# Regrouping the first feed-forward's down projection into four groups, with its block ring, block semaphore counts and first-block timing adjusted to match

A Trainium2 kernel in raw Bass, reviewed for correctness before it was run.

## The reference

~~~python
import math
import jax
import jax.numpy as jnp
from jax import lax
import numpy as np
import jax, jax.numpy as jnp
D_MODEL = 1024
BATCH = 1
SEQ = 1024
DEPTH = 1
MIX_WIDTH = D_MODEL
PLE_DIM = 256
DA_WIDTH = MIX_WIDTH // 2
DA_HEADS = 4
DA_V_DIM = DA_WIDTH // DA_HEADS
DA_HEAD_DIM = DA_V_DIM // 2
ROT_DIM = DA_HEAD_DIM // 4
ROPE_THETA = 500000.0
Q_BLOCK = 128
HG_WIDTH = MIX_WIDTH - DA_WIDTH
HG_HEADS = 4
HG_KEY_DIM = HG_WIDTH // HG_HEADS
HG_VAL_DIM = HG_WIDTH // HG_HEADS
CHUNK = 64
D_FF = 2816
CONV_WIDTH = 3
EPS = 1e-6
IN_SPLIT_SIZES = (
    DA_HEADS * 2 * DA_HEAD_DIM,
    DA_HEADS * 2 * DA_HEAD_DIM,
    DA_HEADS * DA_V_DIM,
    HG_HEADS * HG_KEY_DIM,
    HG_HEADS * HG_KEY_DIM,
    HG_HEADS * HG_KEY_DIM,
    HG_HEADS * HG_VAL_DIM,
    HG_HEADS * HG_VAL_DIM,
)
IN_COLS = sum(IN_SPLIT_SIZES)
IN_SPLIT_POINTS = tuple(int(c) for c in np.cumsum(IN_SPLIT_SIZES)[:-1])
def rmsnorm(x, g, eps=EPS):
    xf = x.astype(jnp.float32)
    y = xf * lax.rsqrt(jnp.mean(xf * xf, axis=-1, keepdims=True) + eps)
    return (y * g.astype(jnp.float32)).astype(x.dtype)
def partial_rotary(t, positions):
    half = ROT_DIM // 2
    inv_freq = ROPE_THETA ** (-jnp.arange(half, dtype=jnp.float32) / half)
    ang = positions.astype(jnp.float32)[..., None] * inv_freq
    cos = jnp.cos(ang)[:, :, None, None, :]
    sin = jnp.sin(ang)[:, :, None, None, :]
    tr = t[..., :ROT_DIM].astype(jnp.float32)
    x1, x2 = tr[..., :half], tr[..., half:]
    rot = jnp.concatenate([x1 * cos - x2 * sin, x2 * cos + x1 * sin], axis=-1)
    return jnp.concatenate([rot.astype(t.dtype), t[..., ROT_DIM:]], axis=-1)
def diff_attention(q, k, v, lam_q1, lam_k1, lam_q2, lam_k2, subln_g, lambda_init):
    B, S = q.shape[0], q.shape[1]
    f32 = jnp.float32
    lam = (jnp.exp(jnp.sum(lam_q1.astype(f32) * lam_k1.astype(f32)))
           - jnp.exp(jnp.sum(lam_q2.astype(f32) * lam_k2.astype(f32))) + lambda_init)
    scale = DA_HEAD_DIM ** -0.5
    qb = (q * scale).reshape(B, S // Q_BLOCK, Q_BLOCK, DA_HEADS, 2, DA_HEAD_DIM)
    qb = qb.transpose(1, 0, 2, 3, 4, 5)
    def block(qblk):
        s = jnp.einsum('bqhmd,bkhmd->bhmqk', qblk, k, preferred_element_type=f32)
        a = jax.nn.softmax(s, axis=-1)
        w = a[:, :, 0] - lam * a[:, :, 1]
        return jnp.einsum('bhqk,bkhe->bqhe', w.astype(v.dtype), v)
    o = lax.map(block, qb)
    o = o.transpose(1, 0, 2, 3, 4).reshape(B, S, DA_HEADS, DA_V_DIM)
    o = rmsnorm(o, subln_g) * (1.0 - lambda_init)
    return o.reshape(B, S, DA_HEADS * DA_V_DIM)
def _to_chunks(t):
    z, b, s, h, e = t.shape
    return t.reshape(z, b, s // CHUNK, CHUNK, h, e).transpose(2, 0, 1, 4, 3, 5)
def hgrn2_bidirectional(q, zf, zb, v, g, lb_gamma, norm_g, layer):
    B, S = q.shape[0], q.shape[1]
    f32 = jnp.float32
    H, dk, dv = HG_HEADS, HG_KEY_DIM, HG_VAL_DIM
    lb_all = jnp.cumsum(jax.nn.softmax(lb_gamma.astype(f32), axis=1), axis=1)
    lb = lb_all[:, layer].reshape(2, 1, 1, H, dk)
    q4 = q.reshape(B, S, H, dk).astype(f32)
    v4 = v.reshape(B, S, H, dv).astype(f32)
    z = jnp.stack([zf.reshape(B, S, H, dk), zb.reshape(B, S, H, dk)[:, ::-1]], 0).astype(f32)
    log_f = jnp.log(lb + (1.0 - lb) * jax.nn.sigmoid(z))
    k_in = (1.0 - lb) * jax.nn.sigmoid(-z)
    qd = jnp.stack([q4, q4[:, ::-1]], 0)
    vd = jnp.stack([v4, v4[:, ::-1]], 0)
    xs = (_to_chunks(qd), _to_chunks(k_in), _to_chunks(vd), _to_chunks(log_f))
    tri = jnp.tril(jnp.ones((CHUNK, CHUNK), dtype=bool))[:, :, None]
    def step(state, inp):
        qc, kc, vc, gc = inp
        bcum = jnp.cumsum(gc, axis=-2)
        b_last = bcum[..., -1:, :]
        o_inter = jnp.einsum('zbhtk,zbhkv->zbhtv', qc * jnp.exp(bcum), state)
        diff = bcum[..., :, None, :] - bcum[..., None, :, :]
        decay = jnp.exp(jnp.where(tri, diff, -jnp.inf))
        attn = jnp.einsum('zbhtk,zbhtsk->zbhts', qc, decay * kc[..., None, :, :])
        o_intra = jnp.einsum('zbhts,zbhsv->zbhtv', attn, vc)
        k_dec = kc * jnp.exp(b_last - bcum)
        new_state = (jnp.exp(b_last[..., 0, :])[..., None] * state
                     + jnp.einsum('zbhsk,zbhsv->zbhkv', k_dec, vc))
        return new_state, o_inter + o_intra
    state0 = jnp.zeros((2, B, H, dk, dv), f32)
    _, ys = lax.scan(step, state0, xs)
    ys = ys.transpose(1, 2, 0, 4, 3, 5).reshape(2, B, S, H, dv)
    o = ys[0] + ys[1][:, ::-1]
    o = rmsnorm(o, norm_g) * jax.nn.silu(g.reshape(B, S, H, dv).astype(f32))
    return o.reshape(B, S, H * dv).astype(q.dtype)
def conv_glu(h, w_gate, w_up, conv_w, conv_b, w_down):
    S = h.shape[1]
    a = h @ w_gate
    u = h @ w_up
    pad = CONV_WIDTH // 2
    ap = jnp.pad(a, ((0, 0), (pad, pad), (0, 0)))
    c = conv_b
    for j in range(CONV_WIDTH):
        c = c + ap[:, j:j + S] * conv_w[j]
    return (jax.nn.gelu(c, approximate=False) * u) @ w_down
def first_inputs(seed: int = 0) -> dict:
    key = jax.random.key(seed)
    ks = jax.random.split(key, 24)
    f32 = jnp.float32
    def nrm(k, shape, scale):
        return jax.random.normal(k, shape, f32) * scale
    def gain(k, shape):
        return 1.0 + 0.05 * jax.random.normal(k, shape, f32)
    x = nrm(ks[0], (BATCH, SEQ, D_MODEL), 1.0)
    p = nrm(ks[1], (DEPTH, BATCH, SEQ, PLE_DIM), 1.0)
    offsets = jax.random.randint(ks[2], (BATCH, 1), 0, 1024, dtype=jnp.int32)
    positions = offsets + jnp.arange(SEQ, dtype=jnp.int32)[None, :]
    return {
        "x": x,
        "p": p,
        "positions": positions,
        "norm_mix_g": gain(ks[3], (DEPTH, D_MODEL)),
        "w_in": nrm(ks[4], (DEPTH, D_MODEL, IN_COLS), D_MODEL ** -0.5),
        "lam_q1": nrm(ks[5], (DEPTH, DA_HEAD_DIM), 0.1),
        "lam_k1": nrm(ks[6], (DEPTH, DA_HEAD_DIM), 0.1),
        "lam_q2": nrm(ks[7], (DEPTH, DA_HEAD_DIM), 0.1),
        "lam_k2": nrm(ks[8], (DEPTH, DA_HEAD_DIM), 0.1),
        "da_subln_g": gain(ks[9], (DEPTH, DA_V_DIM)),
        "hg_lb_gamma": gain(ks[10], (2, DEPTH + 1, HG_HEADS * HG_KEY_DIM)),
        "hg_norm_g": gain(ks[11], (DEPTH, HG_VAL_DIM)),
        "w_out": nrm(ks[12], (DEPTH, MIX_WIDTH, D_MODEL), MIX_WIDTH ** -0.5),
        "norm_ffn_g": gain(ks[13], (DEPTH, D_MODEL)),
        "w_ffn_gate": nrm(ks[14], (DEPTH, D_MODEL, D_FF), D_MODEL ** -0.5),
        "w_ffn_up": nrm(ks[15], (DEPTH, D_MODEL, D_FF), D_MODEL ** -0.5),
        "ffn_conv_w": nrm(ks[16], (DEPTH, CONV_WIDTH, D_FF), CONV_WIDTH ** -0.5),
        "ffn_conv_b": nrm(ks[17], (DEPTH, D_FF), 0.02),
        "w_ffn_down": nrm(ks[18], (DEPTH, D_FF, D_MODEL), D_FF ** -0.5),
        "norm_ple_g": gain(ks[19], (DEPTH, D_MODEL)),
        "w_ple": nrm(ks[20], (DEPTH, PLE_DIM, D_MODEL), PLE_DIM ** -0.5),
        "w_ple_gate": nrm(ks[21], (DEPTH, D_MODEL, D_MODEL), D_MODEL ** -0.5),
        "final_norm_g": gain(ks[22], (D_MODEL,)),
    }
def first_block(x, p, positions, norm_mix_g, w_in, lam_q1, lam_k1, lam_q2, lam_k2,
              da_subln_g, hg_lb_gamma, hg_norm_g, w_out, norm_ffn_g, w_ffn_gate,
              w_ffn_up, ffn_conv_w, ffn_conv_b, w_ffn_down, norm_ple_g, w_ple,
              w_ple_gate, final_norm_g):
    B, S = x.shape[0], x.shape[1]
    for i in range(DEPTH):
        h = rmsnorm(x, norm_mix_g[i])
        proj = h @ w_in[i]
        da_q, da_k, da_v, hg_q, hg_zf, hg_zb, hg_v, hg_g = jnp.split(proj, IN_SPLIT_POINTS, axis=-1)
        da_q = partial_rotary(da_q.reshape(B, S, DA_HEADS, 2, DA_HEAD_DIM), positions)
        da_k = partial_rotary(da_k.reshape(B, S, DA_HEADS, 2, DA_HEAD_DIM), positions)
        da_v = da_v.reshape(B, S, DA_HEADS, DA_V_DIM)
        lambda_init = 0.8 - 0.6 * math.exp(-0.3 * i)
        o_da = diff_attention(da_q, da_k, da_v, lam_q1[i], lam_k1[i], lam_q2[i], lam_k2[i],
                              da_subln_g[i], lambda_init)
        o_hg = hgrn2_bidirectional(hg_q, hg_zf, hg_zb, hg_v, hg_g, hg_lb_gamma, hg_norm_g[i], i)
        x = x + jnp.concatenate([o_da, o_hg], axis=-1) @ w_out[i]
        x = x + conv_glu(rmsnorm(x, norm_ffn_g[i]), w_ffn_gate[i], w_ffn_up[i],
                         ffn_conv_w[i], ffn_conv_b[i], w_ffn_down[i])
        gate = jax.nn.sigmoid(rmsnorm(x, norm_ple_g[i]) @ w_ple_gate[i])
        x = x + (p[i] @ w_ple[i]) * gate
    return rmsnorm(x, final_norm_g)
HEAD_DIM = 64
CONV_HEADS = 4
ATTN_HEADS = 8
SGU_HEADS = 4
CONV_W = CONV_HEADS * HEAD_DIM
ATTN_W = ATTN_HEADS * HEAD_DIM
SGU_W = SGU_HEADS * HEAD_DIM
D_MIX = CONV_W + ATTN_W + SGU_W
D_IN_PROJ = 3 * CONV_W + 3 * ATTN_W + 2 * SGU_W
CHUNK_2 = 128
D_FF_2 = 4 * D_MODEL
def rms_norm(x, g):
    xf = x.astype(jnp.float32)
    y = xf * lax.rsqrt(jnp.mean(xf * xf, axis=-1, keepdims=True) + EPS)
    return (y * g.astype(jnp.float32)).astype(x.dtype)
def short_conv(x, w):
    s = x.shape[1]
    xp = jnp.pad(x, ((0, 0), (CONV_WIDTH - 1, 0), (0, 0)))
    out = w[0] * xp[:, 0:s]
    for j in range(1, CONV_WIDTH):
        out = out + w[j] * xp[:, j:j + s]
    return out
def stick_breaking_attention(q, k, v):
    s_len = q.shape[1]
    scale = HEAD_DIM ** -0.5
    outs = []
    for qb in range(s_len // Q_BLOCK):
        start = qb * Q_BLOCK
        end = start + Q_BLOCK
        qi = q[:, start:end].astype(jnp.float32)
        kj = k[:, :end].astype(jnp.float32)
        vj = v[:, :end].astype(jnp.float32)
        z = jnp.einsum('bqhd,bkhd->bhqk', qi, kj) * scale
        t_pos = start + jnp.arange(Q_BLOCK)[:, None]
        s_pos = jnp.arange(end)[None, :]
        causal = s_pos < t_pos
        log_beta = jax.nn.log_sigmoid(z)
        log_rem = jnp.where(causal, jax.nn.log_sigmoid(-z), 0.0)
        suffix = lax.cumsum(log_rem, axis=3, reverse=True) - log_rem
        weights = jnp.where(causal, jnp.exp(log_beta + suffix), 0.0)
        o = jnp.einsum('bhqk,bkhd->bqhd', weights, vj)
        outs.append(o.astype(v.dtype))
    return jnp.concatenate(outs, axis=1)
def spatial_gating(u, v, g_v, w_s, b_s):
    bsz, s_len, _ = u.shape
    v = v.reshape(bsz, s_len, SGU_HEADS, HEAD_DIM)
    v = rms_norm(v, g_v.reshape(SGU_HEADS, HEAD_DIM))
    v = v.reshape(bsz, s_len // CHUNK_2, CHUNK_2, SGU_HEADS, HEAD_DIM)
    mask = jnp.tril(jnp.ones((CHUNK_2, CHUNK_2), dtype=w_s.dtype))
    w = w_s * mask
    sv = jnp.einsum('gts,bcsge->bctge', w, v) + b_s.T[:, :, None]
    return u * sv.reshape(bsz, s_len, SGU_W)
def second_inputs(seed: int = 0) -> dict:
    key = jax.random.key(seed)
    ks = jax.random.split(key, 17)
    def nrm(k, shape, scale):
        return jax.random.normal(k, shape, jnp.float32) * scale
    def gain(k, shape):
        return 1.0 + 0.05 * jax.random.normal(k, shape, jnp.float32)
    return {
        "x": nrm(ks[0], (BATCH, SEQ, D_MODEL), 1.0),
        "p": nrm(ks[1], (DEPTH, BATCH, SEQ, PLE_DIM), 1.0),
        "norm1_g": gain(ks[2], (DEPTH, D_MODEL)),
        "w_in": nrm(ks[3], (DEPTH, D_MODEL, D_IN_PROJ), D_MODEL ** -0.5),
        "conv_w": nrm(ks[4], (DEPTH, CONV_WIDTH, CONV_W), CONV_WIDTH ** -0.5),
        "q_norm_g": gain(ks[5], (DEPTH, HEAD_DIM)),
        "k_norm_g": gain(ks[6], (DEPTH, HEAD_DIM)),
        "sgu_norm_g": gain(ks[7], (DEPTH, SGU_W)),
        "sgu_w": nrm(ks[8], (DEPTH, SGU_HEADS, CHUNK_2, CHUNK_2), CHUNK_2 ** -0.5),
        "sgu_b": gain(ks[9], (DEPTH, SGU_HEADS, CHUNK_2)),
        "w_out": nrm(ks[10], (DEPTH, D_MIX, D_MODEL), D_MIX ** -0.5),
        "norm2_g": gain(ks[11], (DEPTH, D_MODEL)),
        "w_ff1": nrm(ks[12], (DEPTH, D_MODEL, D_FF_2), D_MODEL ** -0.5),
        "w_ff2": nrm(ks[13], (DEPTH, D_FF_2, D_MODEL), D_FF_2 ** -0.5),
        "norm3_g": gain(ks[14], (DEPTH, D_MODEL)),
        "w_ple_gate": nrm(ks[15], (DEPTH, D_MODEL, D_MODEL), D_MODEL ** -0.5),
        "w_ple_proj": nrm(ks[16], (DEPTH, PLE_DIM, D_MODEL), PLE_DIM ** -0.5),
    }
def second_block(x, p, norm1_g, w_in, conv_w, q_norm_g, k_norm_g, sgu_norm_g, sgu_w, sgu_b,
              w_out, norm2_g, w_ff1, w_ff2, norm3_g, w_ple_gate, w_ple_proj):
    bsz, s_len, _ = x.shape
    split_idx = list(np.cumsum([CONV_W, CONV_W, CONV_W, ATTN_W, ATTN_W, ATTN_W, SGU_W]))
    h = x
    for i in range(DEPTH):
        hn = rms_norm(h, norm1_g[i])
        proj = hn @ w_in[i]
        a_b, a_c, a_h, q, k, v, c_u, c_v = jnp.split(proj, split_idx, axis=-1)
        y_a = a_b * short_conv(a_c * a_h, conv_w[i])
        q = rms_norm(q.reshape(bsz, s_len, ATTN_HEADS, HEAD_DIM), q_norm_g[i])
        k = rms_norm(k.reshape(bsz, s_len, ATTN_HEADS, HEAD_DIM), k_norm_g[i])
        v = v.reshape(bsz, s_len, ATTN_HEADS, HEAD_DIM)
        y_b = stick_breaking_attention(q, k, v).reshape(bsz, s_len, ATTN_W)
        y_c = spatial_gating(jax.nn.gelu(c_u, approximate=False),
                             jax.nn.gelu(c_v, approximate=False),
                             sgu_norm_g[i], sgu_w[i], sgu_b[i])
        h = h + jnp.concatenate([y_a, y_b, y_c], axis=-1) @ w_out[i]
        f = jnp.square(jax.nn.relu(rms_norm(h, norm2_g[i]) @ w_ff1[i]))
        h = h + f @ w_ff2[i]
        gate = jax.nn.sigmoid(rms_norm(h, norm3_g[i]) @ w_ple_gate[i])
        h = h + gate * (p[i] @ w_ple_proj[i])
    return h
def setup_inputs(seed=0):
    out = dict(first_inputs(seed))
    for name, value in second_inputs(seed + 1).items():
        if name != "x":
            out[name + "_2"] = value
    return out
def reference(
    x, p, positions, norm_mix_g, w_in, lam_q1, lam_k1, lam_q2, lam_k2, da_subln_g, hg_lb_gamma,
    hg_norm_g, w_out, norm_ffn_g, w_ffn_gate, w_ffn_up, ffn_conv_w, ffn_conv_b, w_ffn_down,
    norm_ple_g, w_ple, w_ple_gate, final_norm_g, p_2, norm1_g_2, w_in_2, conv_w_2, q_norm_g_2,
    k_norm_g_2, sgu_norm_g_2, sgu_w_2, sgu_b_2, w_out_2, norm2_g_2, w_ff1_2, w_ff2_2, norm3_g_2,
    w_ple_gate_2, w_ple_proj_2,
):
    x = first_block(
        x, p, positions, norm_mix_g, w_in, lam_q1, lam_k1, lam_q2, lam_k2, da_subln_g,
        hg_lb_gamma, hg_norm_g, w_out, norm_ffn_g, w_ffn_gate, w_ffn_up, ffn_conv_w, ffn_conv_b,
        w_ffn_down, norm_ple_g, w_ple, w_ple_gate, final_norm_g,
    )
    return second_block(
        x, p_2, norm1_g_2, w_in_2, conv_w_2, q_norm_g_2, k_norm_g_2, sgu_norm_g_2, sgu_w_2,
        sgu_b_2, w_out_2, norm2_g_2, w_ff1_2, w_ff2_2, norm3_g_2, w_ple_gate_2, w_ple_proj_2,
    )
_drawn_inputs = setup_inputs
def setup_inputs(seed=0):
    import zlib
    import numpy as np
    out = dict(_drawn_inputs(seed))
    spreads = {}
    factors = {'lam_q1': 64.0,
     'hg_lb_gamma': 3.104,
     'ffn_conv_b': 5.149,
     'norm_ple_g': 6.537,
     'q_norm_g_2': 5.144,
     'k_norm_g_2': 7.132,
     'sgu_norm_g_2': 6.376,
     'sgu_b_2': 4.696,
     'norm3_g_2': 36.358}
    for name, (base, spread) in spreads.items():
        noise = np.random.default_rng([zlib.crc32(name.encode()), seed]).standard_normal(out[name].shape)
        drawn = base * np.exp(spread * noise) if base else spread * noise
        out[name] = jnp.asarray(drawn.astype(out[name].dtype))
    for name, factor in factors.items():
        out[name] = (out[name] * factor).astype(out[name].dtype)
    return out
~~~

## The kernel before

This version passed the check below.

Parts that the change does not touch are left out, as marked.

~~~python
import itertools
from contextlib import ExitStack
import numpy as np
import concourse.bass as bass
from concourse import mybir
F32 = mybir.dt.float32
F32R = mybir.dt.float32r
I32 = mybir.dt.int32
ALU = mybir.AluOpType
ACT = mybir.ActivationFunctionType
AX_X = mybir.AxisListType.X
P = 128
T = 1024
HALF = 512
KT = 8
FT = 22
FT2 = 32
PT = 2
NE = 2
HEADS = 4
LEVELS = 7
EPS = 1e-6
SBUF_BASE = 16512
LAMBDA_INIT = 0.2
TWO_PI = 2.0 * np.pi
VEC = {}
_at = 0
for _name, _n in (("norm_mix", 8), ("norm_ffn", 8), ("norm_ple", 8), ("final", 8), ("norm1", 8),
                  ("norm2", 8), ("norm3", 8), ("conv_w0", FT), ("conv_w1", FT), ("conv_w2", FT),
                  ("conv_b", FT), ("conv2_w0", 2), ("conv2_w1", 2), ("conv2_w2", 2), ("qn", 1),
                  ("kn", 1), ("sgu_g", 2), ("subln", 1), ("hgn", 1), ("gamma0", 8), ("gamma1", 8),
                  ("lam", 4)):
    VEC[_name] = _at
    _at += _n
NVEC = _at
DER = {}
# ... lines 37 to 41 left out
NDER = _at
U_DA = 0
U_HG = U_DA + 3 * HEADS
U_OUT = U_HG + 5 * HEADS
U_OUTH = U_OUT + KT
U_PLE = U_OUTH + KT
U_SB = U_PLE + KT
U_CV = U_SB + 3 * HEADS
U_SV = U_CV + 3
U_CV1 = U_SV + 2
U_SU = U_CV1 + 3
U_OUT2 = U_SU + 2
U_PLE2 = U_OUT2 + KT
U_END = U_PLE2 + KT
N_MIX = 0
N_DA = 1
N_HG = N_DA + HEADS
N_FFN = N_HG + HEADS
N_PLE = N_FFN + 1
N_FIN = N_PLE + 1
N_1 = N_FIN + 1
N_QK = N_1 + 1
N_SG = N_QK + HEADS
N_2 = N_SG + 1
N_3 = N_2 + 1
SPREAD = tuple(range(N_DA, N_HG + HEADS - 1))
SPREAD_QK = tuple(range(N_QK + 1, N_QK + HEADS))
def bc_no(n):
    return n + 1 - len([m for m in SPREAD + SPREAD_QK if m <= n])
F_MIX = 0
F_MIX2 = F_MIX + KT
Q_MIX, Q_FFN, Q_PLE, Q_1, Q_2, Q_3 = range(0, 6 * KT, KT)
H_MIX, H_PLE, H_1, H_3 = range(0, 4 * KT, KT)
E_A22, E_S1, E_S3, E_A11, E_S2, E_A12, E_S4 = range(7)
B_OF = ("T4", "T1", "T3", "B11", "T2", "B21", "B22")
BANK = (0, 1, 2, 3, 4, 3, 4)
BANK_FIRST = (0, 4, 1, 6, 5, 6, 5)
COMB = {"T4": 0, "T1": 1, "T3": 2, "T2": 3}
KORD = (0, 4, 1, 5, 2, 6, 3, 7)
KFIN = (4, 5, 6, 7, 0, 1, 2, 3)
DORD = (E_A22, E_A11, E_S1, E_A12, E_S3, E_S2, E_S4)
SUMS = (E_S1, E_S3, E_S2, E_S4)
HIDDEN = ("T4", "T1", "T3", "T2", "B11", "B21", "B22")
KPAIR = KT // 2
SQ_POOL = (0, 6)
T_USED = (3, 6, 8, 10)
class Plan:
    def __init__(self, turn, n_pairs, depths, prior, order, late_order, switch):
        self.turn, self.n_pairs = turn, n_pairs
# ... lines 91 to 96 left out
        self.mid0 = prior.mid0 + prior.n_mids if prior else 0
        self.block0 = prior.block0 + 7 * len(prior.groups) if prior else 0
        self.kinds = [("pair", q, i) for q in range(n_pairs) for i in range(7)]
        self.kinds += [("emb", 0, 0), ("emb", 0, 1)]
# ... lines 101 to 141 left out
            self.load_end[jj, i] += 1
            self.load_no[kind] = self.load_end[jj, i]
        for q in range(n_pairs):
            for i in range(4):
                load(0, i, ("pair", q, i))
        for h in range(2):
            load(0, 2 + h, ("emb", 0, h))
        for ms in self.groups:
            for jj, m in enumerate(ms):
                for i in range(4):
                    load(jj, i, ("down", m, i))
        for h in range(2):
            load(0, 2 + h, ("emb", 1, h))
        self.add0 = prior.add_end if prior else 0
        self.add_end = self.add0 + 28 * len(self.groups)
    def place(self, e):
        return self.slot[e - self.entry0]
    def entry(self, q, i):
        return self.entry0 + self.index["pair", q, i]
    def down_entry(self, m, i):
        return self.entry0 + self.index["down", m, i]
    def emb_entry(self, v, h):
        return self.entry0 + self.index["emb", v, h]
    def done(self, q, i):
        return self.full["pair", q, i]
    def bank_done(self, g, at_, c):
        return self.full["bank", g, DORD[at_], c]
    def added(self, g, at_, c):
        return self.add0 + 28 * g + 4 * at_ + c + 1
    def bank(self, g, at_, c):
        return 4 * ((g + at_ + 1) % 2) + c
    def emb_bank(self, e):
        if e < KT:
            return e % 3
        return (((2, 3, 0), (4, 5, 6))[self.turn])[(e - KT) % 3]
    def emb_done(self, v, h):
        return 2 * KT * self.turn + KT * v + 4 * h + 4
FF1 = Plan(0, FT, (2, 2, 2, 2, 3), None, (1, 3, 0, 2), (1, 3, 2, 0), 18)
FF2 = Plan(1, FT2 // 2, (2,) * 8, FF1, (0, 2, 1, 3), (0, 1, 2, 3), 13)
MAGIC = 1.5 * 2.0**23
_c2 = np.floor((TWO_PI - 6.28125) * 2.0**20) / 2.0**20
TURN = (6.28125, float(_c2), float(np.float32(TWO_PI - 6.28125 - _c2)))
def half_no(u, hf):
    return 2 * u + hf + 1
SEGS = [seg for j in range(KT) for seg in
        ([(j, HALF * (j // 4), P * (j % 4 + 1), True)] + ([(j, 0, HALF, False)] if j >= 4 else []))]
NSEG = len(SEGS)
def filling(u0, n, slots, nk=KT, first=0, end=None):
    steps = [(u, hf, k) for u in range(u0, u0 + n) for hf in range(2) for k in range(nk)][first:end]
    return [steps[i * len(steps) // slots:(i + 1) * len(steps) // slots] for i in range(slots)]
def finished(slot, nk=KT):
    return [(u, hf) for u, hf, k in slot if k == nk - 1]
def da_fill(h):
    return (U_DA + 3 * h + 4, 3) if h + 1 < HEADS else (U_HG + 1, 2)
def da_slots(h):
    if h + 1 < HEADS:
        return filling(*da_fill(h), 3 * KT + 3)
    steps = filling(*da_fill(h), 1)[0]
    return [[steps.pop(0) for _ in range(n)] for n in (1, 1, 0) + (1, 2, 1) * (KT - 1) + (1, 1, 0)]
def da_calm(u):
    h, n = divmod(u - U_DA - 6, 3)
    if h + 1 < HEADS:
        return KT * h + (3, 6, 8)[n], KT * h + (4, 7, 9)[n]
    return ((KT * h + 5, KT * h + 6), (KT * h + 8, KT * h + 8))[n]
def hg_fill(h):
    return (U_HG + 5 * (h + 1), 3)
def hg_slots(h):
    steps = filling(*hg_fill(h), 1)[0]
    counts = (5, 6, 3, 3, 2, 3, 2, 4, 2, 1, 2, 1, 2, 3, 2, 2, 2, 3)
    slots = [[steps.pop(0) for _ in range(n)] for n in counts]
    return slots
def out_fill():
    steps = filling(U_OUT, KT, 1, HEADS, 0, 51)[0]
    counts = (2, 5, 4, 3, 3, 3, 3, 3, 3, 3, 3, 3, 2, 3, 2, 2, 2, 2)
    return [[steps.pop(0) for _ in range(n)] for n in counts]
# ... lines 217 to 229 left out
S_SUM = 13
def bass_two_blocks(nc, io):
    ctx = ExitStack()
    with ctx:
# ... lines 234 to 236 left out
        def sem(name):
            return ctx.enter_context(nc.semaphore(name))
        KB = 1024
# ... lines 240 to 249 left out
        TMP = 188 * KB
# ... lines 251 to 254 left out
        CST = TMP + 8256 + 8192
# ... lines 256 to 258 left out
        VEC_END = CST + 928 + (4 * NVEC + 31) // 32 * 32
        der = at("der", NDER, VEC_END)
        SM_END = VEC_END + (4 * NDER + 31) // 32 * 32
# ... lines 262 to 339 left out
        gb = at("gb", (2, P), S0 + 34 * KB)
        gmask = at("gmask", P, S0 + 35 * KB)
        p_raw = [at(f"p_raw{k}", T, S0 + o * KB) for k, o in enumerate((32, 56))]
        e_hi = at("e_hi", (PT, T), S0 + 40 * KB, F32R)
        e_lo_ = [at(f"e_lo_{k}", T, S0 + o * KB, F32R) for k, o in enumerate((32, 56))]
        emb = [at(f"emb{k}", T, S0 + 4 * k * KB) for k in range(KT)]
        fsq = at("fsq", (2, T), S0 + 40 * KB)
        rstd_f = at("rstd_f", T, S0 + 60 * KB)
        fsq2 = at("fsq2", (2, T), S0 + 8 * KB)
        fss = at("fss", (2, T), S0 + 48 * KB)
        class Operands:
            def __init__(self, name, places, squares, ring_at, stage_at, raw_at, sum_at):
                self.comb = [[at(f"{name}_comb{n}{j}", (4, HALF), pl[n] * KB, F32R) for n in range(2)]
                             for j, pl in enumerate(places)]
                self.stage = [at(f"{name}_stage{j}", (4, HALF), pl[1] * KB) for j, pl in enumerate(places)]
                self.lower = [[at(f"{name}_lower{n}{j}", T, pl[2 + n] * KB, F32R) for n in range(2)]
                              for j, pl in enumerate(places)]
                self.first = [[at(f"{name}_first{n}{j}", HALF, pl[4 + n] * KB, F32R) for n in range(2)]
                              for j, pl in enumerate(places)]
                self.square = [at(f"{name}_square{t}", T, squares[t] * KB) for t in range(2)]
                self.ring = [[at(f"{name}_ring{n}{r}", (3, HALF), o[n] * KB, F32R) for n in range(2)]
                             for r, o in enumerate(ring_at)]
                self.wait_ = [at(f"{name}_wait{r}", (3, HALF), o * KB) for r, o in enumerate(stage_at)]
                self.raw = [quarter] + [[at(f"{name}_raw{jj}{i}", HALF, o * KB)[:, :] for i, o in enumerate(os)]
                                        for jj, os in enumerate(raw_at)]
                self.sums = [asum, chunk] + [at(f"{name}_sum{jj}", HALF, o * KB) for jj, o in enumerate(sum_at)]
            def block(self, name, j, low):
                if name == "B11":
                    return self.first[j][low][:, :]
                if name in ("B21", "B22"):
                    c = HALF * (name == "B22")
                    return self.lower[j][low][:, c:c + HALF]
                return self.comb[j][low][:, COMB[name], :]
        quarter = [w_raw[:, i // 2, i % 2 * HALF:(i % 2 + 1) * HALF] for i in range(4)]
        chunk = at("chunk", HALF, TMP + 8256 + 2048)
        asum = at("asum", HALF, TMP + 8256)
        of1 = Operands("fa", ((0, 8, 32, 36, 40, 42), (120, 24, 64, 44, 84, 86), (48, 104, 16, 92, 20, 22),
                              (56, 96, 76, 68, 72, 74)), (112, 116), ((24, 48), (0, 8), (56, 16)), (-7, 32),
                       ((80, 82, 88, 90), (40, 42, 44, 46)), (84,))
        of2 = Operands("fb", ((0, 8, 16, 20, 24, 26), (28, 36, 44, 48, 52, 54), (56, 96, 72, 76, 64, 66),
                              (104, 120, 80, 84, 68, 70)), (88, 92), ((28, 36), (0, 8), (56, 44)), (-7, 16),
                       ((88, 90, 92, 94),), ())
        hbuf = at("hbuf", (2, T), -15 * KB)
        hcomb = at("hcomb", (4, HALF), 112 * KB)
        late_sq = [of1.square, of2.square]
        pad = at("pad", 1032, TMP)
        uv = at("uv", (2, HALF), TMP + 4128)
        uv_row = uv[:, :, :].rearrange("p a b -> p (a b)")
        def ring(tile, r):
            return tile[:, r // 2, r % 2 * HALF:(r % 2 + 1) * HALF]
        ps = ctx.enter_context(nc.psum_tensor("ps", [P, 8, HALF], F32))
        def banks(a, n=2):
            return ps[:, a:a + n, :].rearrange("p a b -> p (a b)")
        gate_row, conv, upper = banks(5), banks(5), ps[:, 7, :]
        x_back = nc.dram_tensor("x_back", (P, KT, T), F32, kind="Internal").ap()
        qk_factors = nc.dram_tensor("qk_factors", (HEADS - 1, 4, 4, T // 4), F32, kind="Internal").ap()
        hidden = [nc.dram_tensor(f"hidden{ff.turn}", (ff.n_mids, P, 7, HALF), F32, kind="Internal").ap()
                  for ff in (FF1, FF2)]
        factors = nc.dram_tensor("factors", (len(SPREAD), KT, P), F32, kind="Internal").ap()
        rope = nc.dram_tensor("rope", (3, 8, T), F32, kind="Internal").ap()
        vec_in = sem("vec_in")
        param_in = sem("param_in")
        w_in = [sem(f"w_in{s}") for s in range(2)]
        w_hi_done = sem("w_hi_done")
        w_split = sem("w_split")
        acc_full = sem("acc_full")
        acc_free = sem("acc_free")
        x_in = [sem(f"x_in{k}") for k in range(KT)]
        x_out = sem("x_out")
        out_done = sem("out_done")
        h_hi = sem("h_hi")
        h_lo = sem("h_lo")
        sq_ready = sem("sq_ready")
        ss_ready = sem("ss_ready")
        ss_zero = sem("ss_zero")
# ... lines 415 to 537 left out
        def _(sp_):
# ... lines 539 to 612 left out
            def load_quarter(ff, name, q, i):
# ... lines 614 to 619 left out
                elif i == 1:
                    sp_.wait_ge(s_ready, ff.sum_no["pair", q - 1, E_S4])
                    if q == 1:
                        sp_.wait_ge(e_lo, ff.entry(0, E_A12) + 1)
                elif i == 2:
                    sp_.wait_ge(e_lo, ff.entry(q - 1, E_S3) + 1)
# ... lines 626 to 634 left out
            for k in range(2 * KT):
# ... lines 636 to 644 left out
                if k == 4:
                    load_quarter(FF1, "w_gu", 0, 3)
                    load_quarter(FF1, "w_gu", 0, 1)
            def load_down(ff, of, name, m, i):
                g, jj = ff.group_of[m], ff.depth_of[m]
# ... lines 650 to 679 left out
            def load_block(ff, of, n):
# ... lines 681 to 685 left out
                if n >= 2:
                    sp_.wait_ge(block_lo, ff.block0 + n - 1)
                elif n:
                    sp_.wait_ge(f_full, ff.done(ff.n_pairs - 1, E_S4))
# ... lines 690 to 710 left out
            def feed_forward_weights(ff, of, first, second, p_name, emb_name, u0):
# ... lines 712 to 746 left out
                for u in range(u0, u0 + 2):
                    sp_.wait_ge(e_lo, (ff.emb_entry(1, 1) if u > u0 else ff.down_entry(ff.groups[-1][-1], E_S4)) + 1)
                    sp_.dma_start(w_raw[:, u % 2, :], io[emb_name][NE + u - u0]).then_inc(w_in[u % 2], 16)
            feed_forward_weights(FF1, of1, "w_gu", "w_dn", "p", "w_ple", U_PLE)
            weights("w_ple", U_PLE, KT, first=1, skip=NE)
            def spread_qk_factors(p):
# ... lines 753 to 772 left out
        def _(pool):
# ... lines 774 to 837 left out
            def feed_forward(ff, of, q1, u0):
# ... lines 839 to 849 left out
                for q in range(ff.n_pairs):
# ... lines 851 to 855 left out
                    elif ff.turn:
                        pool.wait_ge(e_lo, FF1.down_entry(FF1.groups[-1][0], E_S4) + 1)
                    tt(asum[:, :], quarter[2], quarter[3], ALU.add).then_inc(s_ready, 1)
                    if q or ff.turn:
# ... lines 860 to 869 left out
                    if q:
                        low(ff, ff.entry(q, E_A12), quarter[1])
                    loaded(kind, 1)
                    pool.wait_ge(e_lo, ff.entry(q, E_S2) + 1)
                    tt(asum[:, :], quarter[1], asum[:, :], ALU.subtract).then_inc(s_ready, 1)
                    if q == 0:
                        low(ff, ff.entry(q, E_A12), quarter[1])
                    low(ff, ff.entry(q, E_S4), asum[:, :])
                low(ff, ff.emb_entry(0, 0), quarter[2])
# ... lines 879 to 881 left out
                def down_low(m, i):
                    jj = ff.depth_of[m]
                    src = {E_A22: of.raw[jj][3], E_S3: of.raw[jj][2], E_A11: of.raw[jj][0],
                           E_A12: of.raw[jj][1]}.get(i, of.sums[jj][:, :])
                    low(ff, ff.down_entry(m, i), src)
                def combine(m, i):
# ... lines 888 to 909 left out
                for ms in ff.groups:
                    for lows_of, sums_of in ((E_A22, E_S1), (E_A11, E_S3), (E_S1, E_S2), (E_A12, None),
                                             (E_S3, None), (E_S2, E_S4), (E_S4, None)):
                        for m in ms:
# ... lines 914 to 925 left out
            split(U_OUT, KT, (HALF, HALF))
            lows_and_sums(FF1, U_OUTH, HALF, Q_FFN)
            feed_forward(FF1, of1, Q_PLE, U_PLE)
            split(U_PLE + 2, U_SB - U_PLE)
            split_ahead(U_SB + 2)
# ... lines 931 to 937 left out
        def _(pe):
# ... lines 939 to 1073 left out
            def downward(ff, of, g, at_):
                i = DORD[at_]
                n = 7 * g + at_
                ms = ff.groups[g]
                pe.wait_ge(block_lo, ff.block0 + n + 1)
                if n == 0:
                    pe.wait_ge(hid_ready, 22 + 2 * ff.n_pairs if ff.turn else ff.n_pairs)
# ... lines 1081 to 1345 left out
            for u in range(U_OUTH + 1, U_OUTH + KT):
                for hf in range(2):
                    for k in range(HEADS):
                        gated_half(u, hf, k)
            feed_forward(FF1, of1, U_OUTH + KT - 1, N_FFN, Q_FFN + KT)
            def embedding(n, q0, h0, u0, turn):
                pe.wait_ge(e_out, 2 * KT * turn + KT + 6)
# ... lines 1353 to 1538 left out
        def _(dve):
# ... lines 1540 to 1970 left out
            def add_down(ff, g, at_):
                i = DORD[at_]
                for c in range(4):
                    n = ff.added(g, at_, c)
                    row, hf = {E_S1: (c + KPAIR, 1), E_A12: (c, 0), E_S4: (c, 1)}.get(i, (c + KPAIR, 0))
                    dst = x[:, row, hf * HALF:(hf + 1) * HALF]
                    dve.wait_ge(f_full, ff.bank_done(g, at_, c))
# ... lines 1978 to 1982 left out
                    else:
                        tt(dst, ps[:, ff.bank(g, at_, c), :], dst, ALU.add).then_inc(x_add, 1)
            def block_low(ff, of, n):
                g = n // 7
                if g < len(ff.groups):
                    d = len(ff.groups[g])
                    hi, lo = of.ring[n % 3]
                    dve.wait_ge(block_hi, ff.block0 + n + 1)
                    tt(lo[:, 0:d, :], of.wait_[n % 2][:, 0:d, :], hi[:, 0:d, :].bitcast(F32),
                       ALU.subtract).then_inc(block_lo, 1)
# ... lines 1993 to 1997 left out
            def downs(ff, of, h, gain):
# ... lines 1999 to 2003 left out
                for g in range(len(ff.groups)):
                    for at_ in range(7):
# ... lines 2006 to 2014 left out
                        add_down(ff, g, at_)
                        block_low(ff, of, 7 * g + at_ + 3)
                for k in KFIN:
                    low(k)
# ... lines 2019 to 2032 left out
                tt(uv[:, 0, :], ps[:, bk[E_S2], :], uv[:, 0, :], ALU.add).then_inc(f_read, 1)
                dve.wait_ge(f_read, n + 1)
                tt(between, ps[:, bk[E_S3], :], uv[:, 0, :], ALU.add).then_inc(f_read, 1)
                dve.wait_ge(f_read, n + 2)
                tt(first, ps[:, bk[E_A22], :], between, ALU.add).then_inc(f_read, 1)
                tt(second, between, ps[:, bk[E_S1], :], ALU.subtract).then_inc(f_read, 1)
                tt(uv[:, 1, :], uv[:, 0, :], ps[:, bk[E_S1], :], ALU.subtract).then_inc(f_read, 1)
                dve.wait_ge(f_read, n + 5)
            nc.vector.memset(ss[:, :], 0.0).then_inc(ss_zero, 1)
            for n in range(KT):
                k = KORD[n]
                dve.wait_ge(acc_free, half_no(U_OUT + n, 1))
                add_to_x(U_OUTH + n, k, xpart[n], 2 * (n % 2))
                dve.wait_ge(acc_free, half_no(U_OUTH + n, 1))
                if n % 2:
                    staged(of1, n // 2, "norm_ffn")
                elif n:
                    lows(of1, 0, n // 2 - 1, "norm_ffn")
            lows(of1, 0, KPAIR - 1, "norm_ffn")
            for jj in (2, 3):
                lower_low(of1, 0, jj, "norm_ffn")
            late_sums(0, Q_FFN, 0, 5)
            for at_ in (0, T + 1):
                step(nc.vector.memset(pad[:, at_:at_ + 1], 0.0))
            def gated_tile(q):
                n = 7 * q
                bk = BANK if q else BANK_FIRST
                gate = pad[:, 1:T + 1]
                left, right = pad[:, 1:HALF + 1], pad[:, HALF + 1:T + 1]
                if q == 0:
                    lower_row(FF1, q, right, left, right)
                    late_sums(0, Q_FFN, 5, KT)
                    row_inverse(N_FFN, 1.0 / T)
                    dve.wait_ge(rstd_ready, 2)
                    step(tt(gate, gate, rstd[:, :], ALU.mult))
                else:
                    lower_row(FF1, q, right, gate_row[:, 0:HALF], gate_row[:, HALF:T])
                    if q + 1 == FF1.n_pairs:
                        block_low(FF1, of1, 0)
                    tt(gate, gate_row, rstd[:, :], ALU.mult).then_inc(gated, 1)
                dve.wait_ge(f_full, FF1.done(q, E_A12))
                tt(uv[:, 0, :], ps[:, bk[E_A12], :], rstd[:, 0:HALF], ALU.mult).then_inc(f_read, 1)
                dve.wait_ge(f_full, FF1.done(q, E_S4))
                tt(upper if q else uv[:, 1, :], ps[:, bk[E_S4], :], uv[:, 1, :], ALU.add).then_inc(f_read, 1)
                dve.wait_ge(f_read, n + 7)
                ins = tt(uv[:, 1, :], upper if q else uv[:, 1, :], rstd[:, HALF:T], ALU.mult)
                if q:
                    step(ins)
                else:
                    ins.then_inc(gated, 1)
                dve.wait_ge(tap_first, q + 1)
                step(stt(conv, gate, col("conv_w1", q), conv, ALU.mult, ALU.add))
                stt(conv, pad[:, 2:T + 2], col("conv_w2", q), conv, ALU.mult, ALU.add).then_inc(conv_done, 1)
                if q in (2, 4, 6, 8):
                    differences(slice(q // 2 - 1, q // 2))
                dve.wait_ge(act_done, q + 1)
                if q > 1:
                    dve.wait_ge(hid_out, 48 * (q // 2))
                tt(hbuf[:, q % 2, :], conv, uv_row, ALU.mult).then_inc(hid_ready, 1)
                dve.wait_ge(hid_ready, q + 1)
                if q % 2:
                    hidden_sums(q // 2)
            for q in range(FF1.n_pairs):
                gated_tile(q)
            block_low(FF1, of1, 1)
            block_low(FF1, of1, 2)
            downs(FF1, of1, H_PLE, "norm_ple")
            row_inverse(N_PLE, 1.0 / T)
            def final_low(k):
                dve.wait_ge(h_hi, H_1 + k + 1)
                stt(a_lo[:, k, :], x[:, k, :], dcol("fin_n1", k), a_hi[:, k, :].bitcast(F32), ALU.mult,
                    ALU.subtract).then_inc(h_lo, 1)
            def add_squares(k):
                dve.wait_ge(sq_ready, Q_1 + k + 1)
                tt(fss[:, :, :], fss[:, :, :], (fsq, fsq2)[k == KT - 2][:, :, :], ALU.add).then_inc(ss_ready, 1)
                dve.wait_ge(ss_ready, Q_1 + k + 1)
            def embedding(u0, turn, rs):
                if turn == 0:
                    step(nc.vector.memset(fss[:, :, :], 0.0))
                dve.wait_ge(rstd_ready, rs)
                dve.wait_ge(ss_ready, Q_PLE + KT if turn == 0 else Q_3 + KT)
                dve.wait_ge(e_out, 2 * KT * (turn + 1))
                for k in range(KT):
                    if turn == 0 and k == KT - 1:
                        for j in range(5):
                            final_low(j)
                    leave(u0 + k, pad_a[:, 0, :], 0, 2 if k == 1 else 0)
                    if turn == 0 and k == KT - 1:
                        final_low(5)
                    elif turn == 0 and 0 < k < KT - 2:
                        add_squares(k - 1)
                    for hf in range(2):
                        c = slice(hf * HALF, (hf + 1) * HALF)
                        dve.wait_ge(pg_sig, 2 * (KT * turn + k) + hf + 1)
                        ins = tt(c_buf[:, c], emb[k][:, c], pad_a[:, 0, c], ALU.mult)
                        if hf == 0:
                            ins.then_inc(dve_step, 1)
                            steps[0] += 1
                        else:
                            step(ins)
                    tt(x[:, k, :], x[:, k, :], c_buf[:, :], ALU.add).then_inc(x_done, 1)
                    dve.wait_ge(x_done, KT * turn + k + 1)
# ... lines 2135 to 2263 left out
            def squared_tiles(q):
                n = FF1.n_pairs + 2 * q
                f = 7 * (FF2.pair0 + q)
                bk = BANK if q else BANK_FIRST
# ... lines 2268 to 2272 left out
                else:
                    lower_row(FF2, q, right, gate_row[:, 0:HALF], gate_row[:, HALF:T])
                    if q + 1 == FF2.n_pairs:
                        block_low(FF2, of2, 0)
                stt(pad[:, 0:T], gate_row if q else pad[:, 0:T], 0.0, rstd[:, :], ALU.max, ALU.mult).then_inc(hid_ready, 1)
                dve.wait_ge(f_full, FF2.done(q, E_A12))
                stt(uv[:, 0, :], ps[:, bk[E_A12], :], 0.0, rstd[:, 0:HALF], ALU.max, ALU.mult).then_inc(f_read, 1)
                dve.wait_ge(f_full, FF2.done(q, E_S4))
                tt(upper if q else uv[:, 1, :], ps[:, bk[E_S4], :], uv[:, 1, :], ALU.add).then_inc(f_read, 1)
# ... lines 2282 to 2285 left out
            for q in range(FF2.n_pairs):
                if q in (2, 3):
                    differences(slice(2 * q - 4, 2 * q - 2))
                squared_tiles(q)
            block_low(FF2, of2, 1)
            block_low(FF2, of2, 2)
            downs(FF2, of2, H_3, "norm3")
            row_inverse(N_3, 1.0 / T)
            embedding(U_PLE2, 1, 6)
        @block.scalar
        def _(act):
# ... lines 2297 to 2515 left out
            def leave_embedding(turn, e):
                k, hf = e // 2, e % 2
                act.wait_ge(e_mm, 2 * KT * turn + e + 1)
                av(emb[k][:, hf * HALF:(hf + 1) * HALF], ps[:, (FF1, FF2)[turn].emb_bank(e), :], ACT.Copy).then_inc(e_out, 1)
            def entry_high(ff, of, e):
                if e >= ff.entry_end:
# ... lines 2522 to 2534 left out
                else:
                    jj = ff.depth_of[q] if what == "down" else 0
                    part = {E_A11: 0, E_A12: 1, E_A22: 3}.get(i)
                    if part is not None:
                        act.wait_ge(quarter_in[part] if jj == 0 else raw_in[jj - 1][part],
                                    16 * ff.load_no[what, q, part])
                        src = of.raw[jj][part]
                    else:
                        act.wait_ge(s_ready, ff.sum_no[kind])
                        src = of.raw[jj][2] if i == E_S3 else of.sums[jj][:, :]
                av(ring(w_hi, ff.place(e)), src, ACT.Copy).then_inc(e_hi_done, 1)
            def copy_first(ff, q):
                act.wait_ge(f_full, ff.done(q, E_A11))
                if q == 0:
                    act.wait_ge(ss_ready, (Q_2 if ff.turn else Q_FFN) + SQ_POOL[ff.turn])
                elif ff.turn:
                    act.wait_ge(hid_sq, 2 * q)
                else:
                    act.wait_ge(hid_ready, q)
                bk = BANK if q else BANK_FIRST
                av(uv[:, 0, :], ps[:, bk[E_A11], :], ACT.Copy).then_inc(p1_out, 1)
            def first_tap(q):
                act.wait_ge(gated, q + 1)
                av(conv, pad[:, 0:T], ACT.Identity, scale=col("conv_w0", q), bias=col("conv_b", q)).then_inc(tap_first, 1)
            def gelu(q):
                act.wait_ge(conv_done, q + 1)
                av(conv, conv, ACT.Gelu).then_inc(act_done, 1)
            def squares(q):
                for k, src in enumerate((pad[:, 0:T], uv_row)):
                    act.wait_ge(hid_ready, FF1.n_pairs + 2 * q + k + 1)
                    if k == 0:
                        act.wait_ge(hid_out, 48 * (FF2.mid0 + q))
                    av(hbuf[:, k, :], src, ACT.Square).then_inc(hid_sq, 1)
            def block_high(ff, of, n):
                g, at_ = divmod(n, 7)
                if g >= len(ff.groups):
                    return
                d = len(ff.groups[g])
                if n == 0:
                    act.wait_ge(f_full, ff.done(ff.n_pairs - 1, E_S3))
                elif n < 3:
                    act.wait_ge(f_full, ff.done(ff.n_pairs - 1, E_S4))
                else:
                    act.wait_ge(f_full, ff.bank_done((n - 3) // 7, (n - 3) % 7, 3))
                loads = (ff.block0 + n) // 2 if ff.turn == 0 else 18 - n % 2 + n // 2
                act.wait_ge(block_in[n % 2], 16 * (loads + 1))
                av(of.ring[n % 3][0][:, 0:d, :], of.wait_[n % 2][:, 0:d, :], ACT.Copy).then_inc(block_hi, 1)
            def feed_forward(ff, of, n_stat, first_part, second_part):
                last = ff.n_pairs - 1
                for q in range(ff.n_pairs):
                    for i in range(7):
                        if q == 1 and i == E_A22:
                            keep_rstd(n_stat, 2)
                        if q and i == (E_A22 if q > 1 else E_S3):
                            first_part(q - 1)
                        if q and i == (E_S1 if q > 1 else E_A11):
                            second_part(q - 1)
                        if i == (E_S2 if q else E_S1):
                            copy_first(ff, q)
                        if q == last and i in (E_S2, E_A12):
                            round_embedding(ff.turn, i - E_S2)
                        if q == last and i == E_A12:
                            block_high(ff, of, 0)
                        entry_high(ff, of, ff.entry(q, i) + 4)
                        if q == 0 and i <= E_S3:
                            for n in range(max(2 * i, SQ_POOL[ff.turn]) + 2, min(2 * i + 4, KT)):
                                late_square(ff.turn, n)
                        if q == 0 and i == E_S4:
                            row_sqrt(n_stat)
                first_part(last)
                leave_embedding(ff.turn, 0)
                leave_embedding(ff.turn, 1)
                second_part(last)
                leave_embedding(ff.turn, 2)
                leave_embedding(ff.turn, 3)
                block_high(ff, of, 1)
                entry_high(ff, of, ff.emb_entry(0, 0) + 4)
                for n in range(4, KT):
                    leave_embedding(ff.turn, n)
                entry_high(ff, of, ff.emb_entry(0, 1) + 4)
                block_high(ff, of, 2)
                for g, ms in enumerate(ff.groups):
                    for at_, i in enumerate(DORD):
                        for m in ms:
                            entry_high(ff, of, ff.down_entry(m, i) + 4)
                        block_high(ff, of, 7 * g + at_ + 3)
            def ends(ff, q, gain, u0):
                def high(k):
                    if k < KPAIR:
                        act.wait_ge(x_add, ff.added(len(ff.groups) - 1, 6, k))
                    else:
                        act.wait_ge(x_fin, 2 * ff.turn + k // 2 - 1)
                    av(a_hi[:, k, :], x[:, k, :], ACT.Copy, scale=col(gain, k)).then_inc(h_hi, 1)
                def square(n):
                    if n > 1:
                        act.wait_ge(ss_ready, q + n - 1)
                    av(sq[:, n % 2, 0:T], x[:, KFIN[n], :], ACT.Square).then_inc(sq_ready, 1)
                def leave(n):
                    leave_embedding(ff.turn, KT + n)
                for k in range(4, KT):
                    high(k)
                square(0)
                act.wait_ge(w_in[0], 16 * (u0 // 2 + 1))
                act.wait_ge(f_full, ff.full_end)
                av(w_hi[:, 0, :], w_raw[:, 0, :], ACT.Copy).then_inc(w_hi_done, 1)
                leave(0)
                for k in range(KPAIR):
# ... lines 2642 to 2656 left out
            output_weights_high(U_OUTH + 1, HALF)
            entry_high(FF1, of1, 0)
            for n in range(KT):
                if n + 2 < KT:
                    output_weights_high(U_OUTH + n + 2, HALF)
                elif n == KT - 2:
                    entry_high(FF1, of1, 1)
                else:
                    act.wait_ge(acc_full, half_no(U_OUTH + n, 1))
                    entry_high(FF1, of1, 3)
                act.wait_ge(acc_free, half_no(U_OUTH + n, 1))
                if n % 2:
                    highs(of1, n // 2, "norm_ffn")
                elif n:
                    combined_high(of1, 0, n // 2 - 1)
                if n == KT - 2:
                    entry_high(FF1, of1, 2)
            combined_high(of1, 0, KPAIR - 1)
            for n in range(2):
                late_square(0, n)
            feed_forward(FF1, of1, N_FFN, first_tap, gelu)
            ends(FF1, Q_PLE, "norm_ple", U_PLE)
            def final_high(k):
                if k < KT - 1:
# ... lines 2681 to 2856 left out
def kernel(**inputs):
# ... lines 2858 to 2872 left out
    arrays["pos"] = np.tile(v["positions"].reshape(T // 64, 64), (8, 1))
    vecs = {
        "norm_mix": cols(v["norm_mix_g"], 8), "norm_ffn": cols(v["norm_ffn_g"], 8),
        "norm_ple": cols(v["norm_ple_g"], 8), "final": cols(v["final_norm_g"], 8),
        "norm1": cols(v["norm1_g_2"], 8), "norm2": cols(v["norm2_g_2"], 8),
        "norm3": cols(v["norm3_g_2"], 8), "conv_b": cols(v["ffn_conv_b"], FT),
        "qn": cols(np.tile(v["q_norm_g_2"][0], 2), 1), "kn": cols(np.tile(v["k_norm_g_2"][0], 2), 1),
        "sgu_g": cols(v["sgu_norm_g_2"], 2), "subln": cols(v["da_subln_g"], 1),
# ... lines 2881 to 2883 left out
    for j in range(3):
        vecs[f"conv_w{j}"] = cols(v["ffn_conv_w"][0, j], FT)
        vecs[f"conv2_w{j}"] = cols(v["conv_w_2"][0, j], 2)
    lam = np.zeros((P, 4), v["lam_q1"].dtype)
# ... lines 2888 to 2896 left out
    gate, up = tiles(v["w_ffn_gate"][0]), tiles(v["w_ffn_up"][0])
    arrays["w_gu"] = np.stack([up, gate], 1).reshape(2 * FT, P, T)
    def downs(w):
        return w.reshape(w.shape[0] // P, P, T)
# ... lines 2901 to 2917 left out
    io = {k: nc.dram_tensor(f"in_{k}", a.shape, mybir.dt.from_np(a.dtype), kind="ExternalInput").ap()
          for k, a in arrays.items()}
    io["out"] = nc.dram_tensor("out_x", (P, KT, T), F32, kind="ExternalOutput").ap()
# ... lines 2921 to 2925 left out
~~~

## The change

The first feed-forward's down projection handles its eleven hidden tiles in groups, and each group costs seven block products and 28 additions into `x`. The change regroups them from (2, 2, 2, 2, 3) to (3, 3, 3, 2), which cuts 35 blocks to 28 and lengthens the PSUM accumulations of the first three groups. The three ring places of `of1` are rotated so that the last blocks stay in the same memory as before. Block 0 is now rounded and split after the last pair has finished, and the `block_in` count takes one form for both turns because 28 is even.

~~~diff
--- before.py
+++ after.py
@@ -175,9 +175,9 @@
             return e % 3
         return (((2, 3, 0), (4, 5, 6))[self.turn])[(e - KT) % 3]
     def emb_done(self, v, h):
         return 2 * KT * self.turn + KT * v + 4 * h + 4
-FF1 = Plan(0, FT, (2, 2, 2, 2, 3), None, (1, 3, 0, 2), (1, 3, 2, 0), 18)
+FF1 = Plan(0, FT, (3, 3, 3, 2), None, (1, 3, 0, 2), (1, 3, 2, 0), 18)
 FF2 = Plan(1, FT2 // 2, (2,) * 8, FF1, (0, 2, 1, 3), (0, 1, 2, 3), 13)
 MAGIC = 1.5 * 2.0**23
 _c2 = np.floor((TWO_PI - 6.28125) * 2.0**20) / 2.0**20
 TURN = (6.28125, float(_c2), float(np.float32(TWO_PI - 6.28125 - _c2)))
@@ -373,9 +373,9 @@
         quarter = [w_raw[:, i // 2, i % 2 * HALF:(i % 2 + 1) * HALF] for i in range(4)]
         chunk = at("chunk", HALF, TMP + 8256 + 2048)
         asum = at("asum", HALF, TMP + 8256)
         of1 = Operands("fa", ((0, 8, 32, 36, 40, 42), (120, 24, 64, 44, 84, 86), (48, 104, 16, 92, 20, 22),
-                              (56, 96, 76, 68, 72, 74)), (112, 116), ((24, 48), (0, 8), (56, 16)), (-7, 32),
+                              (56, 96, 76, 68, 72, 74)), (112, 116), ((0, 8), (56, 16), (24, 48)), (-7, 32),
                        ((80, 82, 88, 90), (40, 42, 44, 46)), (84,))
         of2 = Operands("fb", ((0, 8, 16, 20, 24, 26), (28, 36, 44, 48, 52, 54), (56, 96, 72, 76, 64, 66),
                               (104, 120, 80, 84, 68, 70)), (88, 92), ((28, 36), (0, 8), (56, 44)), (-7, 16),
                        ((88, 90, 92, 94),), ())
@@ -2066,10 +2066,8 @@
                     dve.wait_ge(rstd_ready, 2)
                     step(tt(gate, gate, rstd[:, :], ALU.mult))
                 else:
                     lower_row(FF1, q, right, gate_row[:, 0:HALF], gate_row[:, HALF:T])
-                    if q + 1 == FF1.n_pairs:
-                        block_low(FF1, of1, 0)
                     tt(gate, gate_row, rstd[:, :], ALU.mult).then_inc(gated, 1)
                 dve.wait_ge(f_full, FF1.done(q, E_A12))
                 tt(uv[:, 0, :], ps[:, bk[E_A12], :], rstd[:, 0:HALF], ALU.mult).then_inc(f_read, 1)
                 dve.wait_ge(f_full, FF1.done(q, E_S4))
@@ -2093,8 +2091,9 @@
                 if q % 2:
                     hidden_sums(q // 2)
             for q in range(FF1.n_pairs):
                 gated_tile(q)
+            block_low(FF1, of1, 0)
             block_low(FF1, of1, 1)
             block_low(FF1, of1, 2)
             downs(FF1, of1, H_PLE, "norm_ple")
             row_inverse(N_PLE, 1.0 / T)
@@ -2569,15 +2568,15 @@
                 g, at_ = divmod(n, 7)
                 if g >= len(ff.groups):
                     return
                 d = len(ff.groups[g])
-                if n == 0:
+                if n == 0 and ff.turn:
                     act.wait_ge(f_full, ff.done(ff.n_pairs - 1, E_S3))
                 elif n < 3:
                     act.wait_ge(f_full, ff.done(ff.n_pairs - 1, E_S4))
                 else:
                     act.wait_ge(f_full, ff.bank_done((n - 3) // 7, (n - 3) % 7, 3))
-                loads = (ff.block0 + n) // 2 if ff.turn == 0 else 18 - n % 2 + n // 2
+                loads = (ff.block0 + n) // 2
                 act.wait_ge(block_in[n % 2], 16 * (loads + 1))
                 av(of.ring[n % 3][0][:, 0:d, :], of.wait_[n % 2][:, 0:d, :], ACT.Copy).then_inc(block_hi, 1)
             def feed_forward(ff, of, n_stat, first_part, second_part):
                 last = ff.n_pairs - 1
@@ -2592,16 +2591,18 @@
                         if i == (E_S2 if q else E_S1):
                             copy_first(ff, q)
                         if q == last and i in (E_S2, E_A12):
                             round_embedding(ff.turn, i - E_S2)
-                        if q == last and i == E_A12:
+                        if ff.turn and q == last and i == E_A12:
                             block_high(ff, of, 0)
                         entry_high(ff, of, ff.entry(q, i) + 4)
                         if q == 0 and i <= E_S3:
                             for n in range(max(2 * i, SQ_POOL[ff.turn]) + 2, min(2 * i + 4, KT)):
                                 late_square(ff.turn, n)
                         if q == 0 and i == E_S4:
                             row_sqrt(n_stat)
+                if ff.turn == 0:
+                    block_high(ff, of, 0)
                 first_part(last)
                 leave_embedding(ff.turn, 0)
                 leave_embedding(ff.turn, 1)
                 second_part(last)
~~~

## The check

The check is the build for the chip, then a run in the instruction-level simulator with its race detector on. The run must end, and the outputs must be finite and agree with the reference within bounds. The ways it can end:

A. it passes
B. a data race: two accesses to the same memory (SBUF, PSUM or DRAM) that nothing orders, a PSUM bank conflict among them
C. a semaphore race: a wait that different increments can meet, or an increment or clear that is not ordered with a wait and can change what the wait sees
D. deadlock or hang: instructions wait on each other for ever, whether the build finds the cycle, the simulator stops, or the run times out
E. NaN or inf turns up in an output or on the way
F. wrong values: finite, but they differ from the reference by more than the check allows
G. a read of memory that was never written or still holds another tile's data, or an access out of bounds
H. the build refuses the kernel: no space, an operand or instruction that the hardware rules do not allow, or a check of the builder such as low-precision accumulation
I. the chip stops the program with an error

## The review, before the run

**Totals.** 3+3+3+2 = 11 = FT/2, so every hidden tile is still covered. FF1 has 28 blocks, `FF2.block0` is 28 and `FF2.add0` is 112. The visible counts derived from `Plan` follow by themselves.

**`block_in`.** FF1 now loads 14 even and 14 odd blocks. In FF2, `(ff.block0 + n) // 2` is 14 + n//2 for either parity, so the wait is 16·(15 + n//2). This is right. The old 18/17 split belonged to 35 blocks.

**Ring at the start.** Place 0 is now 0–6 and 8–14 KB, which is T4, T1 and T3 of `comb` j=0. `block_high(0)` waits for the last pair's E_S4, and its low half comes after all of `gated_tile`. Places 1 and 2 are also written after E_S4. This is safe. No cycle appears: ACT's wait needs only PE progress and load 0.

**Ring at the end.** The last block was n=34 in place 1 (0, 8). It is now n=27 in place 0, again (0, 8). Blocks 26 and 25 sit at (24, 48) and (56, 16), as blocks 33 and 32 did. The early rewriting of upper `a_hi`/`a_lo` rows in `ends`/`downs` therefore meets the same picture.

**Staging.** `wait_` holds three tiles in both places, and block 1 waits for the last E_S4. The last block now stages at 32 KB instead of −7 KB. `block_low` reads it on DVE before the closing `low(k)` calls.

**Third depth in group 0.** `of1.raw[2]` lies at 40–48 KB, over `first` of j=0 and `lower1` of j=1. Its sum lies at 84 KB, over `first0` of j=1. These were formerly touched only in the last group. Now the loads follow directly on the last pair, and B21/B22 are read up to E_S4. The waits are in `load_down`, which is unchanged and not shown, so this is a second doubtful place. The lookahead `emb_entry(0, 0) + 4` is now A22 of the third tile, so ACT needs that load earlier. A cycle would need SP to put block 4 ahead of it, which is unlikely.

**PSUM at the end of the down projection (least trusted).** `bank` returns `4 * ((g + at_ + 1) % 2) + c`, so the half used by the final block depends on the number of groups.

- Before: g=4, at_=6 gives 11 % 2 = 1, so the final product is in banks 4–7. The at_=5 product is in banks 0–3.
- FF2: g=7, at_=6 gives 0, so the final product is in banks 0–3. The at_=5 product is in banks 4–7.
- After, FF1: g=3, at_=6 gives 10 % 2 = 0, so the final product is in banks 0–3. The at_=5 product is in banks 4–7.

The late embedding products use `((2, 3, 0), (4, 5, 6))[self.turn]`, which is unchanged. Those tuples name the half not holding the final product: 2, 3, 0 beside 4–7 in FF1, and 4, 5, 6 beside 0–3 in FF2. With four groups FF1 needs the other half, yet it still gets 2, 3, 0.

PE goes from the final S4 block into bank 2 for e=8. DVE must first read that bank in `tt(dst, ps[:, ff.bank(g, at_, c), :], dst, ALU.add)`, which brings `x_add` to 111. A wait designed for the old layout covers only the at_=5 additions, 105–108 in the new count, and those now free banks 4–7.

Embedding weights are prepared ahead and depend on no final addition, and `e_out` does not order the first late embedding product after a final addition. `f_full` orders DVE after PE, not PE's next write after DVE's read. The Trainium skill's PSUM page says a PE write and a VectorE access to one bank and quadrant at once is a hardware collision, not something arbitrated. A hidden PE wait on the full 112 additions would close this, but then the per-turn bank choice would have little purpose.

**Numerics.** Longer accumulation in fp32 PSUM is harmless.

Chances: A 13, B 67, C 2, D 7, E 1, F 5, G 3, H 1, I 1.

Forecast: B.

## The result

The version failed with a data race.

~~~text
PsumBankConflict: PSUM bank conflict (core 0): DVE READ(ps) and the earlier PE WRITE(ps) both use PSUM bank 0, partitions 0-31, and nothing orders them: the earlier instruction is PE instruction #6699 and engine DVE is only synchronized with PE instructions through #6672. Two engines may not access one 2048-byte PSUM bank within the same 32-partition quadrant at the same time, reads included and whether or not their bytes overlap (here partitions 0-127 on PE and 0-127 on DVE): the bank is one single-ported RAM per partition and the hardware does not arbitrate. On trn2 the NEFF runs to completion and NRT reports TRAINIUM_NC_ERROR_TYPE_PSUM_COLLISION (NRT_EXEC_COMPLETED_WITH_ERR, code 1004), a colliding read can return corrupted data and a colliding Activation or DVE write is mostly dropped; measured for every pairing of a PE write, an Activation read or write and a DVE read or write in one block, clean across quadrants and across banks. Order the two with a semaphore wait, or put them on different banks. (neuron-cc's scheduler fences such pairs, in a pass concourse does not run; Tile serializes the accesses to each PSUM bank.)
Prior Instruction I-11671 :  PE Matmult out=[dt.float32@ps_set:[[4096, 128], [1, 512]]] in=[dt.float32r@e_lo_1_166_set:[[1024, 128], [1, 512]], dt.float32r@w_hi_56_set+1920:[[2048, 128], [1, 128]]] start_tensor_calc=False stop_tensor_calc=True tile_size=(128, 128) tile_position=(0, 0)  update:S[e_mm]++1
Current Instruction I-21255 : DVE TensorTensor wait:S[x_add]>=105 out=[dt.float32@x_53_set+512:[[8192, 128], [1, 512]]] in=[dt.float32@x_53_set+512:[[8192, 128], [1, 512]], dt.float32@ps_set:[[4096, 128], [1, 512]]] op=AluOpType.subtract  update:S[x_add]++1
~~~

## The repair

A later version passed the same check. Against the failing version:

~~~diff
--- before.py
+++ after.py
@@ -167,19 +167,19 @@
     def bank_done(self, g, at_, c):
         return self.full["bank", g, DORD[at_], c]
     def added(self, g, at_, c):
         return self.add0 + 28 * g + 4 * at_ + c + 1
     def bank(self, g, at_, c):
         return 4 * ((g + at_ + 1) % 2) + c
     def emb_bank(self, e):
         if e < KT:
             return e % 3
-        return (((2, 3, 0), (4, 5, 6))[self.turn])[(e - KT) % 3]
+        return ((4, 5, 6))[(e - KT) % 3]
     def emb_done(self, v, h):
         return 2 * KT * self.turn + KT * v + 4 * h + 4
 FF1 = Plan(0, FT, (3, 3, 3, 2), None, (1, 3, 0, 2), (1, 3, 2, 0), 18)
 FF2 = Plan(1, FT2 // 2, (2,) * 8, FF1, (0, 2, 1, 3), (0, 1, 2, 3), 13)
 MAGIC = 1.5 * 2.0**23
 _c2 = np.floor((TWO_PI - 6.28125) * 2.0**20) / 2.0**20
 TURN = (6.28125, float(_c2), float(np.float32(TWO_PI - 6.28125 - _c2)))
 def half_no(u, hf):
     return 2 * u + hf + 1
~~~

## Why

**The fault.** The new grouping changes which half of PSUM holds the last down-projection product. The late embedding products keep the banks chosen for the old grouping. Two lines have to agree and no longer do:

- `return 4 * ((g + at_ + 1) % 2) + c` gives the bank of block `at_` in group `g`.
- `return (((2, 3, 0), (4, 5, 6))[self.turn])[(e - KT) % 3]` gives the bank of late embedding product `e`.

Before the change FF1 had five groups, so the final block was g=4, at_=6, and 11 % 2 = 1 put it in banks 4–7. The at_=5 block was in banks 0–3, where 2, 3 and 0 lie. After the change the final block is g=3, at_=6, and 10 % 2 = 0 puts it in banks 0–3. The at_=5 block is now in banks 4–7. The tuple for turn 0 is still 2, 3, 0, so it names three banks of the final product.

**The message, counted out.**

- The DVE instruction writes `x_53_set+512`, which is row 0, second half. In `add_down` only E_S4 with c=0 has that destination.
- `ff.bank(3, 6, 0)` is bank 0, and `added(3, 6, 0)` is 84 + 24 + 0 + 1 = 109.
- The wait `x_add` >= 105 equals `added(3, 5, 0)`, which fits group 3. The `subtract` belongs to a branch that is left out.
- The PE instruction reads `e_lo_1`, increments `e_mm` and writes bank 0. ACT takes out the products with e < 8 before it rounds block 2, so they precede the final block and this is a late one. The third place of (2, 3, 0) is taken by e = 10 and e = 13. `e_lo_1` is read from its start, the first 512 of its 1024 columns, and `k, hf = e // 2, e % 2` in `leave_embedding` gives that half to even e, so this is e = 10.

`add_down` waits on `f_full` before it reads the bank, and that orders DVE after the final block's matmuls into that bank. Nothing ordered the later embedding matmul against that read. DVE was synchronized only through PE #6672, while the writer is #6699. In the order the tool lists, the embedding write reached bank 0 before the S4 product had been taken out.

**The repair.** `return ((4, 5, 6))[(e - KT) % 3]` serves both turns; the doubled parentheses still make a plain three-element tuple. Both feed-forwards now have an even number of groups, 4 and 8, so both end with at_=6 in banks 0–3 and at_=5 in banks 4–7. The late embedding therefore uses only the half whose last readers are the at_=5 additions.

This is a cure. The final product and the late embedding no longer share a bank, so the late embedding does not overwrite the product before DVE reads it. `leave_embedding` calls the same `emb_bank`, so the ACT reader follows the move.

**What has nothing to do with it.** The line `return e % 3` for the early products is unchanged. The rotated ring places, the later block 0 in `block_high` and `block_low`, the single `loads` formula and the third depth in group 0 all remain in the version that passes.

**Not settled.** The PE wait that lets the late embedding start is not printed. The passing run shows that it suffices when the banks belong to the at_=5 block, but not which `x_add` value it uses. Keeping (2, 3, 0) and making PE wait for all 112 additions should also order the accesses, at the cost of a stall (not run).

## On a chip

It can do harm on a chip; whether the two accesses meet depends on timing. The Trainium skill's PSUM page says a TensorE write and a VectorE access to one bank and quadrant at once raise a collision error with corrupted reads, and the tool message says the same of trn2. If the embedding write lands wholly before the read, as in the tool's order, DVE subtracts a bank that no longer holds what the final block left there, so `x` is wrong even without a collision.

## The review in hindsight

The review was right in letter and cause. The deciding step was to evaluate `bank` for the last two blocks before and after the change, and to set the result beside the unchanged `emb_bank`: "With four groups FF1 needs the other half, yet it still gets 2, 3, 0." Comparing with FF2, whose group count is even and whose tuple is (4, 5, 6), showed what the tuples were meant to avoid. It also saw that a wait covering only additions 105–108 would now protect banks 4–7.

Two details differ from the report. The review traced e=8 into bank 2, with the reader at `x_add` 111. The reported pair is on bank 0, where DVE's first addition of the final block, c=0, meets a write that PE made in a later embedding product. All of banks 2, 3 and 0 were exposed by the same arithmetic. It also quoted the `ALU.add` line as the reader, while the reported instruction is a `subtract` from the branch that is left out; this does not affect the argument.

The second doubtful place, the third depth in group 0, proved harmless in the checked run: the repaired version keeps it and passes.

## What to carry to other kernels

When a change alters a trip count or the number of groups, evaluate every bank or slot formula that takes a parity for the last trip, before and after. Then compare it with each hard-coded bank list used by the stage that follows. A wait on the consumer that orders it after the producer does not protect the bank from the producer's next write: that write has to be ordered after the read, or go to a bank whose earlier reads are already ordered before it.
